# A change to a kernel

A Trainium2 kernel in raw Bass. Each change is traced through the code before it is run; then its result is given, and at the end why.

## The inputs

From the reference program:

~~~python
D_MODEL = 1024
BATCH = 1
SEQ = 256
DEPTH = 2
GRID_W = 64
CTX_LEN = 256
N_SUB = 3
D_FF = 2816
NA_HEADS = 8
NA_HEAD_DIM = 64
NA_KH = 8
NA_KW = 16
ML_HEADS = 4
ML_HEAD_DIM = 128
ML_CHUNK = 128
ROPE_THETA = 10000.0
SG_CHUNK = 128
SG_WIDTH = 2048
SG_GROUPS = 8
NA_WIDTH = NA_HEADS * NA_HEAD_DIM
ML_WIDTH = ML_HEADS * ML_HEAD_DIM
MIX_WIDTH = NA_WIDTH + ML_WIDTH
N_GATES = 4 * ML_HEADS
P_EVEN = 3 * NA_WIDTH + 4 * ML_WIDTH + N_GATES
SPLITS = (NA_WIDTH, 2 * NA_WIDTH, 3 * NA_WIDTH, 3 * NA_WIDTH + ML_WIDTH, 3 * NA_WIDTH + 2 * ML_WIDTH,
          3 * NA_WIDTH + 3 * ML_WIDTH, 3 * NA_WIDTH + 4 * ML_WIDTH)
N_EVEN = (DEPTH + 1) // 2
N_ODD = DEPTH // 2
EPS = 1e-6
HEAD_DIM = 64
BLOCK = 128
A_HEADS = 8
A_KV_HEADS = 2
WINDOW = 128
B_HEADS = 8
FOX_BIAS_INIT = 3.0
C_HEADS = 8
IDX_HEADS = 4
IDX_DIM = 64
DSA_TOPK_MAX = 256
D_HEADS = 8
MLA_Q_RANK = 256
MLA_KV_RANK = 128
MLA_NOPE = 64
MLA_ROPE = 32
MLA_V = 64
N_EXPERTS = 16
N_GROUPS = 4
TOPK_GROUPS = 1
def setup_inputs(seed=0):
    out = dict(first_inputs(seed))
    for name, value in second_inputs(seed + 1).items():
        if name != "x":
            out[name + "_2"] = value
    return out
def setup_inputs(seed=0):
    import zlib
    import numpy as np
    out = dict(_drawn_inputs(seed))
    spreads = {}
    factors = {'na_rpb': 8.0,
     'ml_head_g': 4.599,
     'sg_ln_g': 4.643,
     'sg_ln_b': 8.0,
     'even_b_f_2': 64.0,
     'even_sinks_2': 5.742,
     'odd_q_norm_2': 8.0,
     'odd_kv_norm_2': 8.0}
    for name, (base, spread) in spreads.items():
        noise = np.random.default_rng([zlib.crc32(name.encode()), seed]).standard_normal(out[name].shape)
        drawn = base * np.exp(spread * noise) if base else spread * noise
        out[name] = jnp.asarray(drawn.astype(out[name].dtype))
    for name, factor in factors.items():
        out[name] = (out[name] * factor).astype(out[name].dtype)
    return out
~~~

## The kernel

This version passes the check below. Parts that the changes do not touch are left out, as marked.

~~~python
from contextlib import ExitStack, nullcontext
import numpy as np
import concourse.bass as bass
from concourse import mybir
F32 = mybir.dt.float32
F32R = mybir.dt.float32r
I32 = mybir.dt.int32
ALU = mybir.AluOpType
ACT = mybir.ActivationFunctionType
AX = mybir.AxisListType
P = 128
D = 1024
# ... lines 13 to 35 left out
    def then_inc(self, sem, n):
        return self
# ... lines 38 to 52 left out
    def wait_ge(self, signal, *key):
        n = signal.count if not key else signal.at.get(key, 0) if self.counting else signal.at[key]
        if self.heard.get(signal, 0) < n:
            self.heard[signal] = n
            self.e.wait_ge(signal.sem, n)
# ... lines 58 to 75 left out
def program(nc, dram):
# ... lines 77 to 83 left out
    dve_out = signal("s_dve_out")
    pool_out = signal("s_pool_out")
# ... lines 86 to 230 left out
    def moe_room(l):
        q = Room()
        moes.append(q)
        with ExitStack() as ph:
# ... lines 235 to 246 left out
            q.flag = sb(ph, f"flag{l}", [1, 4], I32)
# ... lines 248 to 317 left out
    def tensor_program(e):
# ... lines 319 to 976 left out
        def moe(l):
# ... lines 978 to 997 left out
            b = bank(("rank", l), dve_out, "flag", l)
# ... lines 999 to 1005 left out
            def scatter(g, b0, after=None):
                for d in range(KC):
# ... lines 1008 to 1010 left out
                    w.wait_ge(pool_out, "zero", l)
# ... lines 1012 to 1111 left out
            w.wait_ge(dve_out, "flag", l)
            for g in range(4):
                was = (result.count, dict(w.heard), dict(st.drain), st.tile, len(order))
                with e.If(e.value_load(q.flag[0:1, g:g + 1], min_val=0, max_val=1) == 0):
# ... lines 1116 to 1153 left out
    def scalar_program(e):
# ... lines 1155 to 1602 left out
            st.units = attention("od", OD, od.a)
            p(3, "oqc", query, 0.125, m0=1, units=(2, 3))
            pump(100)
            pad()
            attend(5)
            def turned(i):
                w.wait_ge(result, "turn", "od", i)
                e.activation(hh[:, 2 * i:2 * i + 2, T:2 * T], banks[bank_of["turn", "od", i]][:].rearrange("p (c t) -> p c t", c=2),
                             ACT.Copy).then_inc(*act_out("turn h", "od", i))
            for i in (2, 3):
                turned(i)
                attend(1)
            for _ in range(14):
                attend(1)
                taken(2)
            taken(2)
            for i in (0, 1):
                turned(i)
            act_out.mark("odd phase")
            taken(2 + 4 * KC)
        def moe(l, *before):
            q = moes[l]
            w.wait_ge(result, "aff", l)
            w.wait_ge(dve_out, *before)
            w.wait_ge(result, *before)
            e.activation(q.rows[:], banks[bank_of["aff", l]][0:16, 0:T], ACT.Sigmoid).then_inc(*act_out("aff", l))
            for s_ in range(2):
                for half in range(2):
                    w.wait_ge(result, "xt", l, s_, half)
                    e.activation(q.Xt[:, s_, 512 * half:512 * half + 512], banks[bank_of["xt", l, s_, half]][:],
                                 ACT.Copy).then_inc(*act_out("xt", l, s_, half))
            def gather(g, ds):
                w.wait_ge(result, "h read", *(("moe", l, g - 1) if g else ("wo0", "wo1")[l:l + 1]))
                for d in ds:
                    w.wait_ge(result, "xe", l, g, d)
                    e.activation(hh[:, d, 0:T], banks[bank_of["xe", l, g, d]][:, 0:T], ACT.Copy).then_inc(*act_out("xe", l, g, d))
            gather(0, range(KC))
            def group(g, n):
                S = n // P
                blocks = [(s_, s_ == S - 1, slice(P * s_, P * s_ + P)) for s_ in range(S)]
                def ended(ins, last, *key):
                    if last:
                        ins.then_inc(*act_out(*key))
                def gate(x):
                    taken(4 * KC)
                    w.wait_ge(result, "moe a", l, g, x)
                    if x:
                        w.wait_ge(dve_out, "mH", l, g, x - 1)
                    for s_, last, _ in blocks:
                        b = banks[x % 2 if S == 1 else s_]
                        ended(e.activation(q.s[:, s_, :], b[:], ACT.Silu), last, "silu m", l, g, x)
                def turn_h(x):
                    w.wait_ge(result, "turn h", l, g, x)
                    if x >= 2:
                        w.wait_ge(result, "down", l, g, x - 2)
                    for s_, last, c in blocks:
                        o = banks[3 if S == 1 else 2 + s_][:].rearrange("p (c t) -> p c t", c=4)
                        ended(e.activation(q.HH[:, x % 2, :, c], o, ACT.Copy), last, "HH", l, g, x)
                gate(0)
                taken(4 * KC)
                gate(1)
                turn_h(0)
                taken(4 * KC)
                for x in range(1, 4):
                    taken(2 * KC)
                    turn_h(x)
                    if x == 3 and g < 3:
                        gather(g + 1, (0, 1))
                    taken(2 * KC)
                    if x < 3:
                        gate(x + 1)
                        taken(4 * KC)
                for part in range(2):
                    if g < 3:
                        gather(g + 1, (2 + 2 * part, 3 + 2 * part))
                    taken(2 * KC)
                if g < 3:
                    gather(g + 1, (6, 7))
                w.wait_ge(result, "pt", l, g)
                if g:
                    w.wait_ge(result, "scat", l, g - 1, KC - 1)
                e.activation(q.PT[:], banks[0][:], ACT.Copy).then_inc(*act_out("PT", l, g))
                w.wait_ge(result, "down", l, g, 3)
                for half in range(2):
                    o = slice(512 * half, 512 * half + 512)
                    for s_, last, _ in blocks:
                        ended(e.activation(q.YH[:, s_, o], banks[4 + 2 * s_ + half][:], ACT.Copy), last, "YH", l, g, half)
            w.wait_ge(dve_out, "flag", l)
            for g in range(4):
                was = (act_out.count, slab_high.count, dict(w.heard), st.tile, st.split)
                with e.If(e.value_load(q.flag[0:1, g:g + 1], min_val=0, max_val=1) == 0):
                    group(g, P)
                now, heard = (act_out.count, slab_high.count), w.heard
                act_out.count, slab_high.count, w.heard, st.tile, st.split = was[0], was[1], dict(was[2]), was[3], was[4]
                with e.Else():
                    group(g, T)
                assert now == (act_out.count, slab_high.count)
                w.heard = {s: min(n, heard[s]) for s, n in w.heard.items() if s in heard}
        first_mods()
        norm(0, [(0, 0, 1), (2, 0, 1)], ffns[1].tmp)
        ffn(1, 0)
        root(1, 2 * T)
        norm(1, [(0, 3, 4), (2, 3, 4)], tmpm, 1)
        act_out.mark("mixer0 norm")
        mixer0()
        ffn(2, 2)
        ffn(3, 3)
        act_out.mark("ffn 3")
        gating_mixer()
        ffn(4, 5)
        act_out.mark("ffn 4")
        even_mixer()
        layer_norm(0, False)
        moe(0, "even phase")
        act_out.mark("moe 0")
        layer_norm(1, True, ["moe", 0, 3])
        st.fine = True
        odd_mixer()
        st.fine = False
        layer_norm(2, False)
        moe(1, "odd phase")
        layer_norm(3, False)
    def vector_program(e):
        w = Lane(e)
        st = Room()
        st.tile, st.split, st.fine, st.host, st.selection, st.units = 0, 0, False, False, iter(()), iter(())
        mods = ModSums()
        def split_upto(n):
            while st.split < min(n, 4 * len(order)):
                i, c = divmod(st.split, 4)
                m = min(4 - c, n - st.split)
                o = slice(512 * c, 512 * (c + m))
                w.wait_ge(slab_high, st.split + m)
                e.tensor_tensor(wl[i % NB][:, o], raw[i % NR][:, o], wh[i % NB][:, o].bitcast(F32), ALU.subtract).then_inc(*slab_low(st.split + m))
                if c + m == 4:
                    slab_low.mark("slab", i)
                st.split += m
        def taken(n):
            for i in range(-(-st.tile // 4), -(-(st.tile + n) // 4)):
                if st.host and i and i % 4 == 0:
                    mod_sums()
                    for n_ in mods.advance(4):
                        mod_block(n_)
                if st.fine or i % 4 == 0:
                    split_upto(i + 4 * NB - 3 if st.fine else i + 4 * NB)
            st.tile += n
        def pad():
            st.tile += -st.tile % TILES
        def pad4():
            st.tile += -st.tile % 4
        def behind():
            w.wait_ge(dve_out)
        def mod_block(n):
            g, k = divmod(n, KC)
            src = mring[:, n % NM, :]
            w.wait_ge(mod_in[n % NM], n)
            for who in range(both(g)):
                acc, c = macc[:, g % 2, who, :], cvec[:, k, who:who + 1]
                if k == 0:
                    w.wait_ge(result, "macc read", g - 2)
                    e.tensor_scalar(acc, src, c, None, ALU.mult).then_inc(*dve_out("block", n, who))
                else:
                    w.wait_ge(dve_out, "block", n - 1, who)
                    e.scalar_tensor_tensor(acc, src, c, acc, ALU.mult, ALU.add).then_inc(*dve_out("block", n, who))
            dve_out.mark("block", n)
            if k == KC - 1:
# ... lines 1769 to 2371 left out
        def selection():
# ... lines 2373 to 2375 left out
            for qb in range(2):
# ... lines 2377 to 2406 left out
                e.tensor_scalar(wk, s, od.m8[:, 7:8], None, ALU.is_gt).then_inc(*dve_out("gt", qb))
# ... lines 2408 to 2509 left out
                                hh[:, 2 * i:2 * i + 2, T:2 * T].bitcast(F32), ALU.subtract).then_inc(*dve_out("turn l", "od", i))
            for i in (2, 3):
                turned(i)
                attend(1)
            for _ in range(14):
                attend(1)
                taken(2)
            taken(2)
            for i in (0, 1):
                turned(i)
            dve_out.mark("odd phase")
            taken(2)
            for d in range(KC):
                taken(4)
                for i in (d,) if d > 5 else (d - 1, d) if d % 2 else ():
                    w.wait_ge(result, "wo1", d)
                    residual("wo1", i, None, T * (i % 2) if i < 6 else 0)
        def moe(l, *before):
            q = moes[l]
            aff, sl, m1, e1, e2, gt = q.R
            one = q.gs[:, 1, :].rearrange("p (q g) -> p q g", q=2)
            def step(ins, *key):
                ins.then_inc(*dve_out("moe", l, *key))
            w.wait_ge(act_out, *before)
            w.wait_ge(result, *before)
            w.wait_ge(result, "aff t", l)
            e.tensor_copy(aff[:], banks[bank_of["aff t", l]][:, 0:32].rearrange("p (q x) -> p q x", q=2)).then_inc(*dve_out("aff t", l))
            w.wait_ge(const_in[f"rb{l}"], 0)
            behind()
            step(e.tensor_tensor(sl[:], aff[:], bc(q.rb[:], 2), ALU.add), "sel")
            s4 = sl[:].rearrange("p q (g x) -> p (q g) x", x=4)
            behind()
            for i, x, n in ((0, 0, 3), (3, 1, 2), (5, 2, 1)):
                step(e.tensor_tensor(q.pr[:, :, i:i + n], s4[:, :, x + 1:4], s4[:, :, x:x + 1].to_broadcast([P, 8, n]), ALU.add), "pair", i)
            behind()
            step(e.tensor_reduce(q.gs[:, 0, :], q.pr[:], AX.X, ALU.max), "best pair")
            g4 = [q.gs[:, i, :].rearrange("p (q g) -> p q g", q=2) for i in range(4)]
            src, dst, tmp = g4[0], g4[1], g4[2]
            behind()
            step(e.tensor_reduce(q.sm[:, 0, :], src, AX.X, ALU.max), "best group")
            behind()
            step(e.tensor_tensor(tmp, src, q.sm[:, 0, :].unsqueeze(2).to_broadcast([P, 2, 4]), ALU.is_equal), "equal")
            w.wait_ge(const_in[f"first{l}"], 0)
            behind()
            step(e.tensor_tensor(tmp, tmp, bc(q.first[:, 0:4], 2), ALU.mult), "order")
            behind()
            step(e.tensor_reduce(q.sm[:, 1, :], tmp, AX.X, ALU.max), "first")
            behind()
            step(e.tensor_tensor(dst, tmp, q.sm[:, 1, :].unsqueeze(2).to_broadcast([P, 2, 4]), ALU.is_equal), "group")
            behind()
            step(e.tensor_scalar(q.gs[:, 3, :], q.gs[:, 1, :], 1.0, BIG, ALU.subtract, ALU.mult), "others")
            behind()
            step(e.tensor_tensor(m1[:].rearrange("p q (g x) -> p (q g) x", x=4), s4, q.gs[:, 3, :].unsqueeze(2).to_broadcast([P, 8, 4]),
                                 ALU.add), "m1")
            behind()
            for t in range(2):
                step(e.max(q.top[:, t, :], m1[:, t, :]), "top", t)
            behind()
            step(e.memset(q.top[:, :, 2:8], -4 * BIG), "two")
            behind()
            for t in range(2):
                step(e.match_replace(e2[:, t, :], q.top[:, t, :], m1[:, t, :], -3 * BIG), "picked", t)
            behind()
            step(e.tensor_scalar(e1[:], e2[:], -3 * BIG, None, ALU.is_equal), "experts")
            behind()
            step(e.tensor_tensor(gt[:], e1[:], aff[:], ALU.mult), "weights")
            behind()
            step(e.tensor_reduce(q.sm[:, 2, :], gt[:], AX.X, ALU.add), "weight")
            behind()
            step(e.reciprocal(q.sm[:, 3, :], q.sm[:, 2, :]), "1/weight")
            behind()
            e.tensor_tensor(gt[:], gt[:], q.sm[:, 3, :].unsqueeze(2).to_broadcast([P, 2, 16]), ALU.mult).then_inc(*dve_out("gates", l))
            for s_ in range(2):
                for half in range(2):
                    c = slice(512 * half, 512 * half + 512)
                    w.wait_ge(act_out, "xt", l, s_, half)
                    e.tensor_tensor(q.Xl[:, s_, c], banks[bank_of["xt", l, s_, half]][:], q.Xt[:, s_, c].bitcast(F32),
                                    ALU.subtract).then_inc(*dve_out("xt l", l, s_, half))
            b = banks[bank_of["rank", l]]
            w.wait_ge(result, "rank", l)
            behind()
            step(e.tensor_copy(q.rank[:], b[:, 0:8].rearrange("p (q g) -> p q g", q=2)), "rank")
            behind()
            e.tensor_scalar(q.flag[:], b[0:1, 8:12], 128.0, None, ALU.is_gt).then_inc(*dve_out("flag", l))
            w.wait_ge(const_in[f"iota{l}"], 0)
            behind()
            for g in range(4):
                for t in range(2):
                    e.tensor_scalar(q.Pm[:, g, t, :], q.iota[:], q.rank[:, t, g:g + 1], one[:, t, g:g + 1],
                                    ALU.is_equal, ALU.mult).then_inc(*dve_out("pm", l, g))
            def scatter(g, b0):
                for d in range(KC):
                    w.wait_ge(result, "scat", l, g, d)
                    if g:
                        w.wait_ge(dve_out, "moe x", l, g - 1, d)
                    e.scalar_tensor_tensor(X[:, d, 0:T], X[:, d, 0:T], ALPHA if g == 0 else 1.0, banks[b0 + d % 2][:, 0:T], ALU.mult,
                                           ALU.add).then_inc(*dve_out("moe x", l, g, d))
            def gather(g, ds):
                for d in ds:
                    w.wait_ge(act_out, "xe", l, g, d)
                    e.tensor_copy(hl[:, d, 0:T], banks[bank_of["xe", l, g, d]][:, T:2 * T]).then_inc(*dve_out("xe l", l, g, d))
            gather(0, range(KC))
            def group(g, n):
                S = n // P
                blocks = [(s_, s_ == S - 1, slice(P * s_, P * s_ + P)) for s_ in range(S)]
                def ended(ins, last, *key):
                    if last:
                        ins.then_inc(*dve_out(*key))
                w.wait_ge(result, "ge", l, g)
                behind()
                e.tensor_copy(q.gG[:, 0:S, :], banks[bank_of["ge", l, g]][:, 0:4 * S].rearrange("p (s x) -> p s x", x=4)).then_inc(*dve_out("ge", l, g))
                def up(x):
                    taken(4 * KC)
                    w.wait_ge(result, "moe b", l, g, x)
                    w.wait_ge(dve_out, "ge", l, g)
                    w.wait_ge(act_out, "silu m", l, g, x)
                    if x:
                        w.wait_ge(result, "turn h", l, g, x - 1)
                    for s_, last, _ in blocks:
                        ended(e.scalar_tensor_tensor(q.H[:, s_, :], q.s[:, s_, :], q.gG[:, s_, x:x + 1], banks[2 + s_][:],
                                                     ALU.mult, ALU.mult), last, "mH", l, g, x)
                def turn_h(x):
                    w.wait_ge(act_out, "HH", l, g, x)
                    for s_, last, c in blocks:
                        o = banks[3 if S == 1 else 2 + s_][:].rearrange("p (c t) -> p c t", c=4)
                        ended(e.tensor_tensor(q.HL[:, x % 2, :, c], o, q.HH[:, x % 2, :, c].bitcast(F32), ALU.subtract), last, "HL", l, g, x)
                taken(4 * KC)
                if g:
                    scatter(g - 1, 2)
                up(0)
                taken(4 * KC)
                turn_h(0)
                up(1)
                for x in range(1, 4):
                    taken(2 * KC)
                    turn_h(x)
                    if x == 3 and g < 3:
                        gather(g + 1, (0, 1))
                    taken(2 * KC)
                    if x < 3:
                        taken(4 * KC)
                        up(x + 1)
                for part in range(2):
                    if g < 3:
                        gather(g + 1, (2 + 2 * part, 3 + 2 * part))
                    taken(2 * KC)
                if g < 3:
                    gather(g + 1, (6, 7))
                for half in range(2):
                    o = slice(512 * half, 512 * half + 512)
                    w.wait_ge(act_out, "YH", l, g, half)
                    for s_, last, _ in blocks:
                        ended(e.tensor_tensor(q.YL[:, s_, o], banks[4 + 2 * s_ + half][:], q.YH[:, s_, o].bitcast(F32), ALU.subtract),
                              last, "YL", l, g, half)
            for g in range(4):
                was = (dve_out.count, slab_low.count, dict(w.heard), st.tile, st.split)
                with e.If(e.value_load(q.flag[0:1, g:g + 1], min_val=0, max_val=1) == 0):
                    group(g, P)
                now, heard = (dve_out.count, slab_low.count), w.heard
                dve_out.count, slab_low.count, w.heard, st.tile, st.split = was[0], was[1], dict(was[2]), was[3], was[4]
                with e.Else():
                    group(g, T)
                assert now == (dve_out.count, slab_low.count)
                w.heard = {s: min(n, heard[s]) for s, n in w.heard.items() if s in heard}
            scatter(3, 2)
        first_mods()
        norm(0, 0, [(0, 0, 1), (2, 0, 1)], 2 * T, ffns[1].tmp)
        st.host = True
        ffn(1, 0)
        st.host = False
        for n in mods.advance(200):
            mod_block(n)
        mod_sums()
        norm(1, 1, [(0, 3, 4), (2, 3, 4)], 2 * T, tmpm)
        dve_out.mark("mixer0 norm")
        mixer0()
        ffn(2, 2)
        ffn(3, 3)
        dve_out.mark("ffn 3")
        gating_mixer()
        ffn(4, 5)
        dve_out.mark("ffn 4")
        even_mixer()
        layer_norm(0, False)
        moe(0, "even phase")
        dve_out.mark("moe 0")
        layer_norm(1, True)
        st.fine = True
        odd_mixer()
        st.fine = False
        layer_norm(2, False)
        moe(1, "odd phase")
        layer_norm(3, False)
    def pool_program(e):
        w = Lane(e)
        def load(name):
            t, view = views[name]
            e.dma_start(t[:], view).then_inc(*const_in[name](0))
        def phase(*key):
            w.wait_ge(act_out, *key)
            w.wait_ge(dve_out, *key)
            w.wait_ge(result, *key)
        def mod(n):
            g, k = divmod(n, KC)
            l, term = divmod(g, 9)
            e.dma_start(mring[:, n % NM, :], dram["wmod"][l, P * k:P * k + P, D * term:D * term + D]).then_inc(*mod_in[n % NM](n))
        for name in ("ident", "bmod", "ng", "lng"):
            load(name)
        w.wait_ge(first_in[KC - 1], 0)
        for n in range(2 * KC, 2 * KC + NM):
            mod(n)
        for n in range(2 * KC + NM, 18 * KC):
            w.wait_ge(dve_out, "block", n - NM)
            mod(n)
        w.wait_ge(act_out, "mixer0 norm")
        w.wait_ge(dve_out, "mixer0 norm")
        load("namask")
        for u in range(16):
            if u >= 2:
                w.wait_ge(dve_out, "bias sum", u - 2)
            _, qb, h = NA[u]
            e.dma_start(na.bias[:, 0, u % 2, :], dram["nabias"][:, h, qb, :]).then_inc(*bias_in[u % 2](u))
        phase("mixer0 phase 1")
        for name in ("mlcs", "swap", "gateb", "sel4", "mlmask", "headg"):
            load(name)
        phase("ffn 3")
        for name in ("sglg", "sglb", "sgws", "sgbs"):
            load(name)
        phase("ffn 4")
        for name in ("swdist", "causal", "sinks", "bf", "sel8"):
            load(name)
        for l, before in ((0, "even phase"), (1, "odd phase")):
            if l:
                phase("moe 0")
# ... lines 2744 to 2748 left out
            e.memset(moes[l].YH[:, 1, :].bitcast(F32), 0.0).then_inc(*pool_out("zero h", l))
            e.memset(moes[l].YL[:, 1, :].bitcast(F32), 0.0).then_inc(*pool_out("zero", l))
# ... lines 2751 to 2774 left out
    signals = [result, act_out, dve_out, pool_out, slab_high, slab_low, *raw_in, *mod_in, *first_in, *bias_in, x_in, *out_sent, *const_in.values()]
# ... lines 2776 to 2946 left out
~~~

## The check

Each version is built for the chip and then run in the instruction-level simulator with its race detector on. The run must end, and the outputs must be finite and agree with the reference within bounds. A version can fail by a data race, a semaphore race, a deadlock, NaN or inf, wrong values, a read of memory that it has not written, or a refusal by the build. The simulator fills memory that was never written with NaN and refuses most reads of bytes that still belong to an earlier tile.

## Change 1, to the kernel above

~~~diff
--- before.py
+++ after.py
@@ -2590,7 +2590,7 @@
             behind()
             step(e.tensor_copy(q.rank[:], b[:, 0:8].rearrange("p (q g) -> p q g", q=2)), "rank")
             behind()
-            e.tensor_scalar(q.flag[:], b[0:1, 8:12], 128.0, None, ALU.is_gt).then_inc(*dve_out("flag", l))
+            e.tensor_scalar(q.flag[:], b[0:1, 8:12], 8.0, None, ALU.is_gt).then_inc(*dve_out("flag", l))
             w.wait_ge(const_in[f"iota{l}"], 0)
             behind()
             for g in range(4):
~~~

### Trace

1. The diff has one hunk, in `vector_program`, `moe`. The threshold in `e.tensor_scalar(q.flag[:], b[0:1, 8:12], ...)` goes from 128.0 to 8.0. Touched: the values in `q.flag` ([1, 4] int32), and through them the branch that TensorE, ScalarE and VectorE take at `q.flag[0:1, g:g + 1]`. Shape, dtype, bank, increment and waits stay as they were.

2. Legality: the operand is still an immediate beside one PSUM input. VectorE may read PSUM, and the output is SBUF int32. `ALU.is_gt` gives 0 or 1, inside `min_val=0, max_val=1`. The Trainium skill (VectorE page) says instruction immediates are fp32, and 8.0 is exact there.

3. Meaning: flag 0 selects `group(g, P)`, with S = 1, and flag 1 selects `group(g, T)`, with S = 2. Columns 8:12 act as the token count per group. Four groups share 256 tokens, so the mean is 64. Count 5: flag 0 before and after. Count 64: flag 0 before, 1 now. Count 150: 1 both times. No count above 128 can now reach the short form, so no token is cut off. The other direction only processes empty slots.

4. Do empty slots give garbage? `q.Pm[:, g, t, :]` is built over the full iota width, independently of the flag: `(iota == rank) * one`. With 64 tokens, slots 64..255 match no rank and hold zero. `gather` copies `banks[...][:, 0:T]` and `[:, T:2*T]`, full width in both forms, so block 1 of `hh` and `hl` is written, with zeros, before use. Its gates in `q.gG[:, 1, :]` come from `banks[bank_of["ge", l, g]][:, 0:8]`. Silu of zero is zero, and H block 1 is finite.

5. Does the long form write all it reads? For S = 2, `gate` writes `q.s[:, 0, :]` and `q.s[:, 1, :]` from banks 0 and 1; `up` reads banks 2 and 3 and writes both H blocks; `turn_h` writes `HH` and `HL` with c = 0:128 and 128:256; YH and YL take banks 4, 5, 6, 7. Every block of these buffers has its writer.

6. Are increments attached to the last block enough? `ended` fires only at s_ = 1. DVE `up` waits "silu m", then multiplies. ACT `gate(x)` waits "mH" x-1 before rewriting `q.s`. `turn_h` on DVE waits "HH", whose increment follows both ACT reads on a strict FIFO engine, so ACT and DVE do not read banks 2/3 together. At the end DVE waits "YH" half 0 (banks 4, 6), while ACT may be on 5, 7: different banks. Half 1 is ordered likewise.

7. Mixed sequences: suppose group 1 is long and group 2 has 5 tokens. Group 2 writes only YH and YL block 0, and block 1 keeps group 1's finite values. PT is copied full width from bank 0; its block 1 is zero for group 2 if it transposes the Pm matrix, so the stale product is zero. If group 0 is short, `e.memset(moes[l].YH[:, 1, :]...)` supplies zeros, and YL likewise. If group 0 is long, does its YH write race with those memsets? The tensor program waits `pool_out, "zero", l` in `scatter`, but ACT has no printed wait on it. The memsets come at the phase's start after `phase("even phase")`-style waits, while ACT first reaches YH after routing and four x steps. That is a possible missing order. `w.wait_ge(pool_out, "zero", l)` stands at tensor lines 1008-1010, around `scatter`, whose first call position is partly left out.

8. Following that question: ACT writes YH(g=0) block 1 after `w.wait_ge(result, "down", l, g, 3)`. If scatter(0) is first called in group 1, the pool wait comes later than this write, and no printed line orders memset before ACT's write. Lines 2744-2748 and the tensor program's left-out lines could supply the order, for example pool loads of constants that ACT's inputs depend on. `const_in` "rb", "first" and "iota" precede the memsets in pool order if issued there, and so would not order them. Formerly the write hit block 1 only at count > 128 in group 0. Whether line 1010 runs earlier is not visible; that wait sits inside `for d in range(KC)` of `scatter` or just after its condition.

9. Counts: both arms start from the same saved counts, and `assert now == (act_out.count, slab_high.count)` and the DVE assert prove equal increments. `w.heard` takes the minimum. TensorE, ScalarE and VectorE load the same flag after "flag" (DVE's own value load follows `behind()` on the flag increment). No mismatch or hang arises.

10. Weighing: values stay right for every count, and the arms agree in semaphores. The riskiest access is ACT's (and DVE's) write of YH/YL block 1 in group 0 against Pool's memset; its ordering is in part unprinted. The long form is plainly written for any count up to 256, with its banks and blocks complete. The forecast is a pass, with a data race as the residual.

Verdict before the run: it passes the check (chance of passing: 71 in 100).

### Result

The version failed with a data race.

~~~text
RaceCondition: Single-core race (core 0)
WRITE(YH0) without proper synchronization with prior op WRITE(YH0) which is Pool instruction #174, but this WRITE is only synchronized with Pool instructions through #4.
Prior Instruction I-1225 :  PL Memset out=[dt.float32@YH0_set+1024:[[2048, 128], [1, 1024]]] mode=Const constant=0  update:S[s_pool_out]++1
Current Instruction I-3294 : ACT Activation out=[dt.float32r@YH0_set+1024:[[2048, 128], [1, 512]]] in=[dt.float32@bank6_set:[[512, 128], [1, 512]], 0, 1, 0] func=ActivationFunctionType.Copy  update:S[s_act_out]++1
~~~

## Trying a fix

Steps 7 and 8 found it: I-3294 is ACT's YH0 write, I-1225 the `zero h` memset, Pool #174; ACT is ordered only through #4. Each YH/YL writer needs its own `pool_out` wait before block 1. DVE's YL write has the same gap.

~~~diff
--- before.py
+++ after.py
@@ -1683,4 +1683,5 @@
                     w.wait_ge(result, "scat", l, g - 1, KC - 1)
                 e.activation(q.PT[:], banks[0][:], ACT.Copy).then_inc(*act_out("PT", l, g))
+                w.wait_ge(pool_out, "zero", l)
                 w.wait_ge(result, "down", l, g, 3)
                 for half in range(2):
@@ -2658,4 +2659,5 @@
                 for half in range(2):
                     o = slice(512 * half, 512 * half + 512)
+                    w.wait_ge(pool_out, "zero", l)
                     w.wait_ge(act_out, "YH", l, g, half)
                     for s_, last, _ in blocks:
~~~

The count of `zero` includes `zero h`, so both memsets finish before ACT or DVE writes block 1, in either arm. The waits add no increment, and `heard` is restored between arms, so both arms carry them. Pool's memsets likely depend only on the earlier phase, so a deadlock is unlikely. The residual risk is a second race in the long form of group 0, in tensor lines left out. Chance of passing: 87 in 100.

The patched version passed the check.

The run confirms that the reported race is gone and no later fault shows; the patched version was not run on a chip. The patch cures the fault and keeps 8.0. "Each YH/YL writer needs its own" is false: DVE waits for "YH", which ACT now signals after its wait for "zero", so DVE's hunk is redundant, and no run tested it alone. Group 0's short arm writes block 0 alone, so there ACT's wait orders more than the write needs. Pool's dependencies were guessed.

## Why change 1 failed

Two writes of the same bytes by different engines need a wait that orders them, directly or through another engine. The message shows that rule. In the kernel before the change, group 0 likely took the short arm and wrote block 0 alone; its order was equally missing for more than 128 tokens.

On a chip, the skill's overview calls unsynchronised access between engines a real hazard, and a late memset would erase real rows above 128 tokens. For this input both writes are likely zeros, so harm here is unclear.

The trace in hindsight. Step 8 found the exact pair but did not follow it to a verdict: it said left-out lines "could supply the order", and step 10 turned this into "The forecast is a pass, with a data race as the residual". Step 7 also leaned on time ("after routing and four x steps"), which orders nothing.

The printed code pointed to the race, though the left-out tensor lines could not be checked. DVE runs `if g: scatter(g - 1, 2)`, so group 0's scatter is handled in group 1, and ACT's wait on "scat" is also under `if g:`. No printed ACT or DVE line of the failing version waits on `pool_out`. Step 3 had already shown that a count such as 64 now takes the long arm, which makes block 1's write new and likely. Step 8 also misplaced the tensor wait: it is the printed line 1011, inside the `for d` loop of `scatter`, not one of lines 1008-1010.

The second pair, YL on DVE, was named in step 10.

To carry over. When a changed threshold sends more cases into a wider branch, list each block that only that branch writes, and find, from the first group on, a wait, direct or through another engine, that orders the write against each access of those bytes by another engine, an initial memset included.
